# A change to a kernel

A Trainium2 kernel in raw Bass. Each change is traced through the code before it is run; then its result is given, and at the end why.

## The inputs

From the reference program:

~~~python
D_MODEL = 2048
BATCH = 1
SEQ = 128
DEPTH = 1
DEC_BATCH = 1
DEC_SEQ = 512
PAST_LEN = 128
GRID_W = 64
D_RNN = 1024
RNN_BLOCKS = 8
RNN_BS = D_RNN // RNN_BLOCKS
CONV_W = 4
CONV_LEFT = 2
LRU_C = 8.0
N_HEADS = 8
HD = 64
VD = 2 * HD
QK_W = N_HEADS * 2 * HD
ATT_W = N_HEADS * VD
Q_BLOCK = 128
ROPE_BASE = 10000.0
ROPE_AXIS_DIM = HD // 2
N_EXPERTS = 16
D_EXPERT = 1024
EC_FACTOR = 2
EPS = 1e-6
IN_COLS = 2 * D_RNN + 2 * QK_W + ATT_W + 2 * D_MODEL
SPLITS = (D_RNN, 2 * D_RNN, 2 * D_RNN + QK_W, 2 * D_RNN + 2 * QK_W, 2 * D_RNN + 2 * QK_W + ATT_W)
kernel_name = 'hybrid_diffusion_rglru_diffattn_ec'
~~~

The reference program's inputs, by name, type and shape:

~~~text
x_prompt: float32 [1, 128, 2048]
x_sample: float32 [1, 512, 2048]
cache_k: float32 [1, 1, 128, 8, 128]
cache_v: float32 [1, 1, 128, 8, 128]
state_rnn: float32 [1, 1, 2, 1024]
c: float32 [1, 2048]
c_ctx: float32 [2048]
w_mod: float32 [1, 2048, 12288]
b_mod: float32 [1, 12288]
g_pre1: float32 [1, 2048]
g_post1: float32 [1, 2048]
g_pre2: float32 [1, 2048]
g_post2: float32 [1, 2048]
w_in: float32 [1, 2048, 9216]
conv_w: float32 [1, 4, 1024]
conv_b: float32 [1, 1024]
lru_wr: float32 [1, 2, 8, 128, 128]
lru_br: float32 [1, 2, 1024]
lru_wi: float32 [1, 2, 8, 128, 128]
lru_bi: float32 [1, 2, 1024]
lru_lam: float32 [1, 2, 1024]
lam_q1: float32 [1, 64]
lam_k1: float32 [1, 64]
lam_q2: float32 [1, 64]
lam_k2: float32 [1, 64]
g_sub: float32 [1, 128]
w_a_out: float32 [1, 1024, 2048]
w_b_out: float32 [1, 1024, 2048]
w_o: float32 [1, 2048, 2048]
w_router: float32 [1, 2048, 16]
w_e_gate: float32 [1, 16, 2048, 1024]
w_e_up: float32 [1, 16, 2048, 1024]
w_e_down: float32 [1, 16, 1024, 2048]
~~~

## The kernel

This version passes the check below. Parts that the changes do not touch are left out, as marked.

~~~python
from contextlib import ExitStack
import numpy as np
import concourse.bass as bass
from concourse import mybir
F32 = mybir.dt.float32
F32R = mybir.dt.float32r
U32 = mybir.dt.uint32
ALU = mybir.AluOpType
ACT = mybir.ActivationFunctionType
AX = mybir.AxisListType
P = 128
D = 2048
N_LAT, N_CTX = 512, 128
N_TOK = N_LAT + N_CTX
TT = N_TOK // P
HALF = N_TOK // 2
KT = D // P
D_RNN = 1024
NB = D_RNN // P
# ... lines 20 to 22 left out
NE = 16
D_EXP = 1024
CAP_LAT, CAP_CTX = 2 * N_LAT // NE, 2 * N_CTX // NE
CAP = CAP_LAT + CAP_CTX
# ... lines 27 to 31 left out
NRAW = 4
NHL = 2
INC = 32
NEH = 3
NSLOT = 8
UNITS = 24
QUADS = [8, 2, 8, 8, 4, 8, NE * 6]
Q_MOD, Q_V, Q_IN, Q_GATE, Q_AB, Q_O, Q_EXP = (sum(QUADS[:i]) for i in range(7))
# ... lines 40 to 62 left out
class Own:
    def __init__(self, eng, sem):
        self.eng, self.sem, self.n, self.off = eng, sem, 0, 0
    def done(self, ins):
        ins.then_inc(self.sem, 1)
        self.n += 1
    def settle(self):
        self.eng.wait_ge(self.sem, self.n + self.off)
# ... lines 71 to 75 left out
def trunk(nc, a, out_ctx, out_lat, out_k, out_v, out_state):
    ctx = ExitStack()
    with ctx:
        base = -(-nc.sbuf_base // 64) * 64
        top = {"at": base}
        def at(name, shape, dt, offset):
            size = int(np.prod(shape[1:])) * 4
            assert offset % 32 == 0 and offset + size <= nc.sbuf_usable_end, (name, offset, size)
            return nc.alloc_sbuf_tensor_at(name, shape, dt, offset=offset)
# ... lines 85 to 92 left out
        UB = D * 4
        raw_at = area(NRAW * UB)
        raw = at("raw", [P, NRAW, D], F32, raw_at)
        split_at = area(NHL * UB)
        w_hi = at("w_hi", [P, NHL, D], F32R, split_at)
        w_lo = at("w_lo", [P, NHL, D], F32R, area(NHL * UB))
        ra, rb = area(KT * N_TOK * 4), area(KT * N_TOK * 4)
        hi = at("hi", [P, KT, N_TOK], F32R, ra)
        lo = at("lo", [P, KT, N_TOK], F32R, rb)
        ident = at("ident", [P, P], F32, area(P * 4))
# ... lines 103 to 106 left out
        stats = at("stats", [P, 64], F32, area(256))
        state_col = at("state_col", [P, 2 * NB], F32, area(64))
# ... lines 109 to 111 left out
        PLACED = {}
        def place(at0, items):
            o, made = at0, {}
            for name, shape, dt in items:
                made[name] = at(name, shape, dt, o)
                PLACED[name] = o
                o += -(-int(np.prod(shape[1:])) * 4 // 64) * 64
            assert o <= s_end, (o, s_end)
            return made
# ... lines 121 to 123 left out
        A = place(s0, [("m_rows", [P, 2, 512], F32), ("spare", [P, 3 * 1024], F32), ("junk0", [P, D], F32),
# ... lines 125 to 145 left out
        C = place(s0, [("rope", [P, 2, N_LAT], F32), ("k_turn", [P, N_LAT], F32), ("q_turn", [P, N_LAT], F32),
# ... lines 147 to 188 left out
        t_out = at("t_out", [P, TT, D], F32, s0)
        late = s0 + TT * UB + 6016
# ... lines 191 to 211 left out
        T = place(s0 + TT * D * 4, [("aff", [P, 16], F32), ("affT", [NE, N_TOK], F32), ("vals", [NE, CAP], F32),
# ... lines 213 to 220 left out
        pick = at("pick", [NE, CAP_LAT], F32, PLACED["wr"] + 768)
        rrows = at("rrows", [64, P], F32, PLACED["affT"])
        bias_in = at("bias_in", [P, 2, KT, NE], F32, s0 + 2048)
        bias_sum = at("bias_sum", [P, 2, NE], F32, s0 + 2048 + 2 * KT * NE * 4)
        assert ra == split_at + 2 * NHL * UB
        we_hi = at("we_hi", [P, NEH, D], F32R, split_at)
        we_lo = at("we_lo", [P, NEH, D], F32R, split_at + NEH * UB)
        eb = split_at + 2 * NEH * UB
        E = place(eb, [("xs", [P, D], F32), ("ye", [P, D], F32), ("hid", [P, D_EXP], F32)])
        xs_hi = at("xs_hi", [P, KT, P], F32R, eb + 20480)
        xs_lo = at("xs_lo", [P, KT, P], F32R, eb + 20480 + KT * P * 4)
        hid_hi = at("hid_hi", [P, 8, P], F32R, eb + 20480 + 2 * KT * P * 4)
        hid_lo = at("hid_lo", [P, 8, P], F32R, late + UB + 192)
        raw2_at = rb + 2 * UB
        assert eb + 20480 + 2 * KT * P * 4 + 8 * P * 4 <= raw2_at and (late + UB + 192 - eb) % (P * 4) == 0
# ... lines 236 to 247 stand in the diff
        d_v = dram("d_v", [N_TOK, D_RNN])
        d_z = dram("d_z", [KT * P, N_TOK])
        d_vec = dram("d_vec", [6, D])
        d_h2 = dram("d_h2", [N_TOK, D])
        d_f = dram("d_f", [N_TOK, D])
        raw_loaded = [sem(f"raw_loaded{i}") for i in range(2 * NRAW)]
        mod_loaded = [sem(f"mod_loaded{i}") for i in range(NMOD)]
        hi_ready = sem("hi_ready")
        lo_ready = sem("lo_ready")
        halves_used = sem("halves_used")
        phase = sem("phase")
        pool_own, dve_own, act_own = sem("pool_own"), sem("dve_own"), sem("act_own")
        par_loaded, x_loaded = sem("par_loaded"), [sem("x_loaded0"), sem("x_loaded1")]
        S = {n: sem(n) for n in (
# ... lines 262 to 281 left out
            "idx_ready", "gathered", "xsT_done", "xs_hi_done", "xs_lo_done", "silu_done", "up_half", "hid_done", "hidT_done",
            "hidT_hi", "hidT_lo", "val_set", "ye_ready", "scattered", "g2_loaded",
            "y_out", "passed", "v_free", "turns0_loaded",
            "stage_free", "g_stage_free", "k_new_free", "o_n_free", "ye_free")}
        LATER = {"state_turned": ("rows_turned", 2), "state_row": ("cols_ready", 1), "state_stored": ("c_loaded", 48),
                 "rrows_turned": ("rows3_turned", 8), "bias_in": ("lam_val", 1), "bias_out": ("lam_spread", 1),
                 "swr_ready": ("a1_ready", 4), "o_squared": ("o_sq", NH), "rcols_ready": ("prm_set", NH),
                 "rs1_sum": ("small_dve", 2 + 2 * NH), "rs1_sqrt": ("small_act", 2), "f_sqrt": ("sqrt_x", TT),
# ... lines 290 to 295 stand in the diff
        CREDIT = {"mod_used": KT, "m_row_ready": 1, "bank_taken": TT, "v_free": 1, "in_taken": 2, "stage_free": 2,
                  "gate_taken": 2, "g_stage_free": 2, "k_new_free": 1, "o_ready": 1, "o_n_free": 1, "pdT_taken": 1,
                  "mix_done": 2, "ye_ready": 4, "ye_free": 1}
        def give(eng, *names):
            for n in names:
                eng.sem_inc(S[n], CREDIT[n])
        def wait(eng, name, value):
            eng.wait_ge(S[name], value + (LATER[name][1] if name in LATER else CREDIT.get(name, 0)))
        def used(n):
            return 2 * n + 2 * NHL
        def half_of(p):
            return slice(p * 1024, (p + 1) * 1024)
        def gate_slot(j):
            return j % 2
        def split_hi(act, quad, j, fine=False, slot=None):
            quad, j = quad + j // NRAW, j % NRAW
            slot = j if slot is None else slot
            u = quad * NRAW + j
            act.wait_ge(raw_loaded[j], (quad + 1) * INC)
            for p in range(2 if fine else 1):
                act.wait_ge(halves_used, 2 * u + (p + 1 if fine else 2))
                s = half_of(p) if fine else slice(0, D)
                act.activation(w_hi[:, j % NHL, s], raw[:, slot, s], ACT.Copy).then_inc(hi_ready, 1 if fine else 2)
        def split_lo(dve, quad, j, fine=False, slot=None):
            quad, j = quad + j // NRAW, j % NRAW
            slot = j if slot is None else slot
            u = quad * NRAW + j
            for p in range(2 if fine else 1):
                dve.wait_ge(hi_ready, 2 * u + (p + 1 if fine else 2))
# ... lines 325 to 332 stand in the diff
        def exp_loads(e, k):
            return (Q_EXP * INC if k % NSLOT < NRAW else 0) + (UNITS // NSLOT * e + k // NSLOT + 1) * 16
        def by_block(x):
            return x.rearrange("p (k n) -> p k n", n=CAP)
        def exp_unit(e, k):
            return Q_EXP * NRAW + e * UNITS + k
        def exp_split_hi(act, e, k):
            first = isinstance(e, int) and e == 0 and k < NEH
            act.wait_ge(raw_loaded[k % NSLOT], exp_loads(e, k))
            act.wait_ge(halves_used, used(Q_EXP * NRAW) if first else 2 * exp_unit(e, k))
            act.activation(we_hi[:, k % NEH, :], raw_slot(k), ACT.Copy).then_inc(hi_ready, 2)
        def exp_split_lo(dve, e, k):
            dve.wait_ge(hi_ready, 2 * exp_unit(e, k) + 2)
            TTn = dve.tensor_tensor
            TTn(we_lo[:, k % NEH, :], raw_slot(k), we_hi[:, k % NEH, :].bitcast(F32), ALU.subtract
                ).then_inc(lo_ready, 2)
        def unit_wait(pe, quad, j):
            pe.wait_ge(lo_ready, 2 * NRAW + 2 * (quad * NRAW + j + 1))
        def start_loaded(eng, i):
            eng.wait_ge(raw_loaded[i % NRAW], (i // NRAW + 1) * INC)
        def v_split_hi(act, kq, fine):
            start_loaded(act, V_AT[kq])
            for p in range(2 if fine else 1):
                act.wait_ge(halves_used, 2 * (Q_V * NRAW + kq) + 2)
# ... lines 357 to 366 left out
        def change(eng, k, drained=True):
            if drained:
                eng.drain().then_inc(phase, 1)
            else:
                eng.sem_inc(phase, 1)
            eng.wait_ge(phase, 4 * k)
        def o_banks(ps_, c):
            return (5 - 3 * (c % 2), 3) if ps_ == 0 else (2 * (c % 2), 2)
        def o_bank_wait(eng, ps_, c, i):
            n = (3, 2)[ps_]
            if i < n - 1:
                eng.wait_ge(S["bank_done"], 2 * (TT - 1) + (2 * c if ps_ == 0 else 8 + c) + i + 1)
            else:
                eng.wait_ge(halves_used, used((Q_O + 4 * ps_ + c + 1) * 4))
        def o_index(ps_, c, i):
# ... lines 382 to 387 stand in the diff
            return x.rearrange("t (q j) -> t j q", j=2)
        def three(pe, out, s_hi, s_lo, m_hi, m_lo, start, stop):
            pe.matmul(out, s_lo, m_hi, start=start, stop=False)
            pe.matmul(out, s_hi, m_lo, start=False, stop=False)
            return pe.matmul(out, s_hi, m_hi, start=False, stop=stop)
        def leave(pe):
# ... lines 394 to 400 left out
        def _(sp):
            def load(quad, j, parts, lag=NRAW):
                sp.wait_ge(lo_ready, 2 * (quad * NRAW + j + 1) + 2 * (NRAW - lag))
                for dst, src in parts:
                    sp.dma_start(dst, src).then_inc(raw_loaded[j], INC // 2)
# ... lines 406 to 415 left out
            def start_load(i, parts):
                if i >= NRAW:
# ... lines 418 to 420 left out
                    else:
                        sp.wait_ge(lo_ready, 2 * NRAW + 2 * (Q_V * NRAW + n + 1))
                for dst, src in parts:
                    sp.dma_start(dst, src).then_inc(raw_loaded[i % NRAW], INC // 2)
# ... lines 425 to 476 left out
            sp.wait_ge(halves_used, used(Q_AB * 4))
            for i, ks in ((1, slice(6, NB)), (0, slice(NB, KT - 1))):
                sp.wait_ge(S[f"z_loaded{i}"], 16 + 16 * i)
                sp.wait_ge(*((S["y_stored"], NB * 16) if i else (S["o_stored"], (NH - 1) * 16)))
# ... lines 481 to 508 left out
            def expert(e):
                for k in range(UNITS):
                    u, first = exp_unit(e, k), isinstance(e, int) and k < NSLOT
                    if not first:
                        sp.wait_ge(lo_ready, 2 * u - 6)
                    elif k < NRAW:
                        sp.wait_ge(lo_ready, 2 * u + 2)
                    elif k == 4:
                        sp.wait_ge(halves_used, used(Q_EXP * 4))
                    elif k == 6:
                        sp.wait_ge(S["o_taken"], 20)
                    elif k == 7:
                        sp.wait_ge(S["h2_stored1"], 2 * 16)
                    if isinstance(e, int) and k == NSLOT:
                        sp.wait_ge(S["gathered"], 16)
                    if k < KT:
                        src = (wg, wu)[k // 8][bass.ds(e * D + k % 8 * 2 * P, 2 * P), :].rearrange(
                            "(p j) f -> p (j f)", j=2)
                    else:
                        src = wd[bass.ds(e * D_EXP + (k - KT) * P, P), :]
                    sp.dma_start(raw_slot(k), src).then_inc(raw_loaded[k % NSLOT], 16)
            expert(0)
# ... lines 531 to 538 stand in the diff
            def plain():
                pool.sem_inc(S["passed"], 1)
            def stored(done, value, free):
                pool.wait_ge(S[done], value)
                pool.sem_inc(S[free], 1)
            def flat(x):
# ... lines 545 to 558 left out
            for dst, src in loads:
                pool.dma_start(dst, src).then_inc(par_loaded, 16)
# ... lines 561 to 563 left out
            for c in range(2):
                wait(pool, "bank_taken", TT * (c + 1))
                if c == 0:
                    for t in range(TT):
                        pool.dma_start(d_f[t * P:(t + 1) * P, :], A["zero"][:]).then_inc(S["zero_stored"], 16)
# ... lines 569 to 573 left out
            def load_recurrent(h):
                pool.dma_start(C["xr"][:], d_proj[bass.ds(h * P, P), :]).then_inc(S["xr_loaded"], 16)
# ... lines 576 to 578 left out
            def load_rows(h, name, n, ready):
                pool.dma_start(C[name][:], d_proj[bass.ds((h + n) * P, P), :]).then_inc(S[ready], 16)
# ... lines 581 to 588 left out
            for u in range(32):
# ... lines 590 to 599 left out
                if u == 30:
                    pool.wait_ge(lo_ready, 2 * NRAW + 2 * (Q_IN * NRAW + 30 + 1))
# ... lines 602 to 610 left out
            pool.sem_inc(phase, 1)
# ... lines 612 to 623 left out
            def load_turned(h):
                for turned, n, ready in (("k_turn", 24, "k_loaded"), ("q_turn", 16, "q_loaded")):
                    for r in range(0, P, HD // 2):
                        pool.dma_start(C[turned][r:r + HD // 2, :],
                                       d_proj[bass.ds((h + n) * P + (r ^ (HD // 2)), HD // 2), 0:N_LAT]).then_inc(S[ready], 16)
            def head(h, last):
# ... lines 630 to 643 left out
                pool.dma_start(d_z[bass.ds(h * P, P), :], L["li0"][:]).then_inc(S["y_stored"], 16)
# ... lines 645 to 660 left out
                if not last:
                    wait(pool, "o_ready", 2 * h + 2)
                    plain()
                    pool.dma_start(d_z[bass.ds((h + 8) * P, P), :], C["o_n"][:]).then_inc(S["o_stored"], 16)
                    stored("o_stored", h * 16 + 16, "o_n_free")
            for i, (g, gain) in enumerate(((4, "g_pre2"), (2, "g_post1"), (5, "g_post2"))):
                for v in range(2):
                    sl = slice(32 * i + 16 * v, 32 * i + 16 * v + 16)
                    pool.dma_start(vec_rows[sl, :], flat(d_mod[v, g * D:(g + 1) * D])).then_inc(S["vrow_loaded"], 16)
                    pool.dma_start(gain_rows[sl, :], flat(a[gain][0])).then_inc(S["vrow_loaded"], 16)
# ... lines 671 to 676 left out
            pool.sem_inc(phase, 1)
# ... lines 678 to 691 left out
            pool.wait_ge(halves_used, used((Q_O + 4) * 4))
# ... lines 693 to 718 left out
            def gather(e):
                pool.wait_ge(S["idx_ready"], e + 1)
                plain()
                pool.indirect_dma_start(E["xs"][0:CAP, :], None, d_h2,
                                        bass.IndirectOffsetOnAxis(T["idx_e"][0:CAP, 0:1], 0)
                                        ).then_inc(S["gathered"], 16)
            def scatter(e):
                wait(pool, "ye_ready", 2 * e + 2)
                plain()
                pool.indirect_dma_start(d_f, bass.IndirectOffsetOnAxis(T["sidx"][0:CAP, 0:1], 0), E["ye"][0:CAP, :],
                                        None, compute_op=ALU.add).then_inc(S["scattered"], 16)
                stored("scattered", (e + 1) * 16, "ye_free")
            gather(0)
# ... lines 732 to 739 stand in the diff
            own = Own(act, act_own)
            r1 = A["rows1"]
            for dst, src in ((r1[0:16, :], a["c"][0]), (r1[16:32, :], a["c_ctx"])):
                act.dma_start(dst, src.rearrange("(r p) -> r p", p=P)).then_inc(S["c_loaded"], 16)
            act.dma_start(ident[:], a["ident"]).then_inc(S["c_loaded"], 16)
            act.wait_ge(S["const_set"], 1)
# ... lines 746 to 748 left out
            act.sem_inc(hi_ready, 2 * Q_V * NRAW)
# ... lines 750 to 788 left out
            act.sem_inc(phase, 1)
# ... lines 790 to 802 left out
            act.activation(A["sp_b"][:], A["sp_a"][:], ACT.Exp, scale=-1.0).then_inc(S["small_act"], 1)
# ... lines 804 to 810 left out
            for u in range(32):
# ... lines 812 to 817 left out
                act.wait_ge(halves_used, used(u + Q_IN * 4 + 1))
# ... lines 819 to 822 left out
            act.sem_inc(phase, 1)
            att = C["att"]
            def branch(k):
                brings = {0: (S["z_loaded0"], 16), 3: (S["z_loaded1"], 32), 6: (S["z_loaded1"], 48), NB: (S["z_loaded0"], 32)}
                if k == 0:
                    act.wait_ge(halves_used, used(Q_AB * 4))
# ... lines 829 to 833 left out
            def ab_second_hi(p):
                act.wait_ge(raw_loaded[1], (Q_AB + 1) * INC)
                act.wait_ge(halves_used, used(Q_AB * 4))
                act.activation(w_hi[:, 1, half_of(p)], raw[:, 1, half_of(p)], ACT.Copy).then_inc(hi_ready, 1)
            def head(h, final):
                def take(j, half):
# ... lines 840 to 842 left out
                    else:
                        act.wait_ge(halves_used, used(h * 4 + Q_GATE * 4 + j + 1))
# ... lines 845 to 861 left out
                def exps(qt):
# ... lines 863 to 867 left out
                    for c in range(2):
                        if qt < TT - 1:
                            dst, src = halves(C["probs"][:, qt % 2, c, :]), ps[:, 2 * c:2 * c + 2, 0:HALF]
                        else:
                            dst, src = C["probs"][:, qt % 2, c, 0:P], ps[:, 2 * c, 0:P]
                        i = 4 * (qt % 2) + c
                        act.activation(dst, src, ACT.Exp, scale=ATT_SCALE, bias=att[:, i:i + 1],
                                       accum_out=att[:, 8 + i:9 + i]).then_inc(S["score_exp"], 1)
# ... lines 876 to 944 left out
            act.sem_inc(phase, 1)
# ... lines 946 to 967 left out
            act.wait_ge(halves_used, used((Q_AB + 4) * 4))
            def squares(ps_, c):
                b, n = o_banks(ps_, c)
                for i in range(n):
# ... lines 972 to 977 left out
                    act.activation((junk_a, junk_b)[ps_][:], ps[:, b + i, :], ACT.Square,
                                   accum_out=stats[:, 16 + 4 * t + c:17 + 4 * t + c]).then_inc(S["o_squared"], 1)
# ... lines 980 to 993 left out
            def take_x2(q, banks, first=0):
                for g in range(first, 4):
                    ks = slice(4 * g, 4 * g + 4)
                    dst = x2T[0][:, ks, :] if q < 3 else x2T_pair[:, ks, (q - 3) * P:(q - 2) * P]
# ... lines 998 to 1005 left out
            def exp_logits(q):
                act.wait_ge(S["logit_max"], q + 1)
                act.activation(T["aff"][:], lg, ACT.Exp, bias=T["sm"][:, 1:2],
                               accum_out=T["sm"][:, 2:3]).then_inc(S["logit_exp"], 1)
# ... lines 1010 to 1052 left out
            for i in range(2):
                act.activation(aff2[:, i, :], lg2[:, i, :], ACT.Exp, bias=T["sm"][:, 2 + i:3 + i],
                               accum_out=T["sm"][:, 4 + i:5 + i]).then_inc(S["logit_exp"], 1)
            act.activation(misc[:, 4:5], eps_col, ACT.Silu)
            for k in range(NEH):
                exp_split_hi(act, 0, k)
            def take_xs(e, par):
# ... lines 1060 to 1065 stand in the diff
                    if k < UNITS:
                        exp_split_hi(act, e, k)
                    else:
                        exp_split_hi(act, e + 1, k - UNITS)
                    if k == 10:
                        act.wait_ge(halves_used, used(exp_unit(e, 8)))
                        act.activation(E["hid"][0:CAP, :].rearrange("p (b n) -> p b n", b=2), ps[0:CAP, a_:a_ + 2, :],
                                       ACT.Silu).then_inc(S["silu_done"], 1)
                    if k == 17:
                        for h in range(2):
                            act.wait_ge(S["hidT_done"], 2 * e + h + 1)
# ... lines 1077 to 1082 stand in the diff
                               ACT.Identity, scale=T["val_e"][0:CAP, :]).then_inc(S["ye_ready"], 1)
            take_xs(0, 0)
            with act.Fori(0, NE // 2 - 1) as i:
                expert(2 * i, 0, False)
# ... lines 1087 to 1115 stand in the diff
            dve.sem_inc(lo_ready, 2 * NRAW + 2 * Q_V * NRAW)
            own = Own(dve, dve_own)
            TS, TTn, STT = dve.tensor_scalar, dve.tensor_tensor, dve.scalar_tensor_tensor
            dve.memset(eps_col, EPS)
            dve.memset(mean_mat[:], 1.0 / P)
            dve.memset(A["ones_row"][:], 1.0).then_inc(S["const_set"], 1)
# ... lines 1122 to 1133 left out
            def norm_diagonal(t):
# ... lines 1135 to 1137 left out
                TS(A["diag"][:, t % 2, :], ident[:], stats[:, 16 + t:17 + t], None, ALU.mult).then_inc(S["xn_ready"], 1)
# ... lines 1139 to 1143 left out
            def mod_columns(s):
# ... lines 1145 to 1149 left out
                dst = A["cols3"][:].rearrange("p (v n) -> p v n", v=2)[:, :, n:n + 4]
# ... lines 1151 to 1157 left out
            def tokens(k):
                dve.wait_ge(S["tok_hi"], k + 1)
                TTn(lo[:, k, :], xT[:, k, :], hi[:, k, :].bitcast(F32), ALU.subtract).then_inc(S["tok_lo"], 1)
# ... lines 1161 to 1171 left out
            dve.sem_inc(phase, 1)
            def take_values(c):
                wait(dve, "v_free", c)
                for t in range(TT):
                    if t < TT - 1:
                        dve.wait_ge(S["bank_done"], c * (TT - 1) + t + 1)
                    else:
                        dve.wait_ge(halves_used, used((Q_V + c + 1) * 4))
                    dve.tensor_copy(v_stage[:, t, :], ps[:, t, :]).then_inc(S["bank_taken"], 1)
            for h in range(4):
# ... lines 1182 to 1185 left out
                if h == 3:
                    dve.sem_inc(S["mod_used"], CREDIT["mod_used"])
                    dve.sem_inc(S["m_row_ready"], 2)
# ... lines 1189 to 1194 left out
            dve.tensor_reduce(A["lams"][0:1, 0:2], A["lamp"][:], AX.X, ALU.add).then_inc(S["small_dve"], 1)
# ... lines 1196 to 1198 left out
            TS(A["lams"][0:1, 5:6], A["lams"][0:1, 4:5], LAM_INIT, None, ALU.add).then_inc(S["lam_val"], 1)
# ... lines 1200 to 1260 left out
            def mod_row2(g):
# ... lines 1262 to 1264 left out
                TTn(m, ps[0:2, 0:4, :], m, ALU.add).then_inc(S["m_row_ready"], 1)
# ... lines 1266 to 1289 left out
            def gates_lo(n):
                wait(dve, "gates_hi", 2 * n + 1)
                TTn(xc_lo[:], xc[:], xc_hi[:].bitcast(F32), ALU.subtract).then_inc(S["gates_lo"], 1)
                wait(dve, "gates_hi", 2 * n + 2)
                TTn(lw_lo[:], C["lru_w"][:], lw_hi[:].bitcast(F32), ALU.subtract).then_inc(S["gates_lo"], 1)
# ... lines 1295 to 1492 left out
            def evict(ps_, c):
                b, n = o_banks(ps_, c)
                for i in range(n):
                    t = (2 + i, i)[ps_]
                    wait(dve, "o_squared", o_index(ps_, c, i))
                    cs = slice(c * 512, (c + 1) * 512)
# ... lines 1499 to 1518 left out
            def first_norm(ps_):
                ts = ((2, 5), (0, 2))[ps_]
                sl = slice(40 + ts[0], 40 + ts[1])
                dve.tensor_reduce(stats[:, sl], stats[:, 16 + 4 * ts[0]:16 + 4 * ts[1]].rearrange("p (t c) -> p t c", c=4),
                                  AX.X, ALU.add).then_inc(S["rs1_sum"], 1)
# ... lines 1524 to 1527 left out
            sm, aff = T["sm"], T["aff"]
# ... lines 1529 to 1546 left out
            def second_shift(q):
                own.settle()
                h = even_odd(h2[:, q % 2, :])
                TTn(h, h, by_parity(shift[:]), ALU.add).then_inc(S["h2_ready"], 1)
            def logits(q):
# ... lines 1552 to 1561 left out
                TS(sm[:, 1:2], sm[:, 0:1], -1.0, None, ALU.mult).then_inc(S["logit_max"], 1)
            def affinities(q):
# ... lines 1564 to 1566 left out
                TS(aff[:], aff[:], sm[:, 3:4], None, ALU.mult).then_inc(S["aff_ready"], 1)
# ... lines 1568 to 1571 left out
            def last_affinities():
# ... lines 1573 to 1579 left out
                TS(sm[:, 2:4], sm[:, 0:2], -1.0, None, ALU.mult).then_inc(S["logit_max"], 1)
# ... lines 1581 to 1590 left out
                dve.tensor_copy(T["affT"][:, 0:2 * P], ps[0:NE, 0, 0:2 * P]).then_inc(S["affT_taken"], 1)
            def take_affinities(q):
                t = ORDER[q]
                dve.wait_ge(S["affT_done"], q + 1)
                dve.tensor_copy(T["affT"][:, t * P:(t + 1) * P], ps[0:NE, 7, 0:P]).then_inc(S["affT_taken"], 1)
# ... lines 1596 to 1614 left out
            def merge_best():
# ... lines 1616 to 1625 left out
                TTn(f, f, idxf_a[:, ::-1], ALU.add).then_inc(S["top_ready"], 1)
# ... lines 1627 to 1691 left out
            best(0, NB_, T["vals"], T["idx"], range(8), 7, 4)
# ... lines 1693 to 1695 left out
            own.done(dve.tensor_copy(T["val_t"][0:CAP, 0:NE], ps[0:CAP, 6, 0:NE]))
            own.done(dve.tensor_copy(T["idx_t"][0:CAP, 0:NE], ps[0:CAP, 7, 0:NE]))
            own.settle()
            dve.tensor_copy(T["idx_e"][0:CAP, :], T["idx_t"][0:CAP, 0:1]).then_inc(S["idx_ready"], 1)
            def take_xs(e, par):
                for g, ks in enumerate(XS_GROUPS):
                    dve.wait_ge(S["xs_hi_done"], 3 * e + g + 1)
# ... lines 1703 to 1708 stand in the diff
                    if k == NEH and not last:
                        dve.wait_ge(S["xsT_done"], 3 * e + 3)
                    if k == 12:
                        wait(dve, "ye_free", e)
                    if k == 17:
                        dve.wait_ge(S["silu_done"], e + 1)
                        for h in range(2):
                            if h == 0:
                                dve.wait_ge(S["up_half"], e + 1)
                            else:
                                dve.wait_ge(halves_used, used(exp_unit(e, KT)))
                            hid = E["hid"][0:CAP, h * 512:(h + 1) * 512]
                            TTn(hid, hid, ps[0:CAP, a_ + 2 + h, :], ALU.mult).then_inc(S["hid_done"], 1)
                        for h in range(2):
                            dve.wait_ge(S["hidT_hi"], 2 * e + h + 1)
                            TTn(hid_lo[:, 4 * h:4 * h + 4, P - CAP:], by_block(ps[:, (a_, b_)[h], 0:4 * CAP]),
                                hid_hi[:, 4 * h:4 * h + 4, P - CAP:].bitcast(F32), ALU.subtract
                                ).then_inc(S["hidT_lo"], 1)
                    if k < UNITS:
                        exp_split_lo(dve, e, k)
                    else:
                        exp_split_lo(dve, e + 1, k - UNITS)
# ... lines 1731 to 1742 stand in the diff
                   T["val_e"][0:CAP, :], None, ALU.mult).then_inc(S["ye_ready"], 1)
            for k in range(NEH):
                exp_split_lo(dve, 0, k)
            take_xs(0, 0)
            with dve.Fori(0, NE // 2 - 1) as i:
                expert(2 * i, 0, False)
# ... lines 1749 to 1776 stand in the diff
            def turn(out, in_, n=P):
                return pe.transpose(out, in_, ident[0:n, 0:n])
            pe.wait_ge(S["c_loaded"], 48)
            turn(ps[:, 7, 0:32], A["rows1"][:], 32).then_inc(S["rows_turned"], 1)
            def turn_x(t):
                pe.wait_ge(S["xn_ready"], t + 1)
# ... lines 1783 to 1809 left out
            def turn_parameters():
                pe.wait_ge(par_loaded, N_PAR * 16)
                turn(ps[:, 4, 0:48], A["rows3"][:], 48)
                turn(ps[:, 5, 0:105], A["rows2"][:], 105).then_inc(S["rows_turned"], 1)
# ... lines 1814 to 1828 left out
            pe.sem_inc(phase, 1)
            pe.wait_ge(S["xt_act"], 2 * TT)
            pe.wait_ge(S["xt_dve"], 2 * TT)
            def wide(quad, c, first_bank_free, out_sem, tok_wait):
                for kq in range(4):
# ... lines 1834 to 1846 left out
                    last.then_inc(halves_used, 2)
            def first_values(k, amid=None):
# ... lines 1849 to 1860 left out
                if k % 4 == 3:
                    last.then_inc(halves_used, 2)
# ... lines 1863 to 1917 left out
            with pe.Fori(0, 4) as g:
                for n in range(8):
                    unit_wait(pe, Q_IN + g * 2 + n // 4, n % 4)
                    for half in range(2):
                        wait(pe, "in_taken", (g * 8 + n) * 2 + half - 1)
                        last = unit_piece(n % 4, half, range(KT), 5 + half)
                        last.then_inc(*((S["in_a_done"], 1) if half == 0 else (halves_used, 2)))
                sum_mod(g)
            pe.sem_inc(phase, 1)
            wait(pe, "bank_taken", 2 * TT)
            wait(pe, "in_taken", 2 * 32)
            def mean_square(h):
                pe.wait_ge(S["o_sq"], h + 1)
                pe.matmul(ps[:, 2, :], mean_mat[:], o_sq[:, 0:N_LAT], start=True, stop=True)
                pe.matmul(ps[:, 3, 0:P], mean_mat[:], o_sq[:, N_LAT:], start=True, stop=True).then_inc(S["ms_done"], 1)
            def head(h, steps):
                def keys():
# ... lines 1935 to 1938 left out
                    turn(ps[:, 7, 0:P], C["k"][:, N_LAT:]).then_inc(S["kt_done"], 1)
# ... lines 1940 to 2009 left out
            def ab_part(j, br, banks, first=False):
# ... lines 2011 to 2023 left out
                last.then_inc(*((S["ab_a"], 1) if br == 0 else (halves_used, 2)))
# ... lines 2025 to 2029 left out
            pe.sem_inc(phase, 1)
            wait(pe, "gate_taken", 2 * 4 * NH)
            pe.wait_ge(lo_ready, 2 * NRAW + 2 * (Q_AB * NRAW + 1) + 1)
# ... lines 2033 to 2051 left out
            def o_unit(ps_, c, kq, amid=None):
# ... lines 2053 to 2055 left out
                for kk in range(4):
# ... lines 2057 to 2073 left out
                    if kk == 3:
                        last.then_inc(halves_used, 2)
# ... lines 2076 to 2111 left out
            def turn_affinities(q):
# ... lines 2113 to 2115 left out
                turn(ps[0:NE, 7, 0:P], T["aff"][:]).then_inc(S["affT_done"], 1)
# ... lines 2117 to 2136 left out
            for c in range(4):
                for kq in range(4):
                    o_unit(0, c, kq)
                    if c == 0 and kq == 3:
                        wait(pe, "mix_done", KT)
                        pe.wait_ge(S["wr_loaded"], 5 * 16)
                        turn(ps[:, 0, 0:64], rrows[:], 64).then_inc(S["rrows_turned"], 1)
# ... lines 2144 to 2168 left out
            turn(ps[0:CAP, 7, 0:NE], T["idx_f"][:], NE).then_inc(S["topT_done"], 1)
# ... lines 2170 to 2176 left out
            def expert_half(e, k, p, out, b, s_hi, s_lo, start, stop, first_bank=None):
                pe.wait_ge(lo_ready, 2 * NRAW + 2 * exp_unit(e, k) + p + 1)
# ... lines 2179 to 2183 left out
                last.then_inc(halves_used, 1)
            def expert(e, par, last_one):
                a_, b_ = 4 * par, 4 - 4 * par
                out = ps[0:CAP, :, :]
                wait(pe, "ye_ready", 2 * e - 2)
                for k in range(KT):
                    for p in range(2):
# ... lines 2191 to 2193 left out
                        expert_half(e, k, p, out, a_ + 2 * (k // 8), xs_hi[:, kt, P - CAP:], xs_lo[:, kt, P - CAP:], kt == 0, kt == KT - 1,
                                    S["up_half"] if k == KT - 1 and p == 1 else None)
                if not last_one:
                    pe.wait_ge(S["gathered"], (e + 1) * 16 + 16)
                    turn_xs(b_, range(4), False)
                for h in range(2):
                    pe.wait_ge(S["hid_done"], 2 * e + h + 1)
                    for k in range(4):
# ... lines 2202 to 2207 stand in the diff
                if not last_one:
                    turn_xs(b_, range(8, 12), True)
                    turn_xs(b_, range(12, 16), True)
                for k in range(8):
                    if k in (0, 4):
                        pe.wait_ge(S["hidT_lo"], 2 * e + k // 4 + 1)
                    for p in range(2):
                        expert_half(e, KT + k, p, out, a_ + 2 * p, hid_hi[:, k, P - CAP:], hid_lo[:, k, P - CAP:], k == 0, k == 7)
            pe.wait_ge(S["gathered"], 16)
            for ks in XS_GROUPS:
                turn_xs(0, range(ks.start, ks.stop), True)
            with pe.Fori(0, NE // 2 - 1) as i:
                expert(2 * i, 0, False)
# ... lines 2221 to 2228 stand in the diff
        "w_e_down"]
_OUTS = [(1, N_CTX, D), (1, N_LAT, D), (1, 1, N_CTX, NH, 2 * HD), (1, 1, N_CTX, NH, 2 * HD), (1, 1, 2, D_RNN)]
def kernel(**inputs):
    import concourse.bacc as bacc
    from concourse.bass_utils import run_bass_kernel_spmd
    nc = bacc.Bacc("TRN2", target_bir_lowering=False, num_devices=1)
    given = {n: np.ascontiguousarray(inputs[n]) for n in _INS}
    given["rope"] = rope_tables()
    given["ident"] = np.eye(P, dtype=np.float32)
# ... lines 2238 to 2241 left out
    outs = [nc.dram_tensor(f"out_{i}", s, F32, kind="ExternalOutput").ap() for i, s in enumerate(_OUTS)]
# ... lines 2243 to 2245 left out
~~~

## The check

Each version is built for the chip and then run in the instruction-level simulator with its race detector on. The run must end, and the outputs must be finite and agree with the reference within bounds. A version can fail by a data race, a semaphore race, a deadlock, NaN or inf, wrong values, a read of memory that it has not written, or a refusal by the build. The simulator fills memory that was never written with NaN and refuses most reads of bytes that still belong to an earlier tile. The race detector takes semaphore waits and drains, with what follows from them, as order. Queue order serves between TensorE's matmuls and transposes, except in the row-tile case below; on another engine it does not order a compute instruction's write after an earlier compute instruction's read, whatever the distance. It also counts as data races, when nothing orders them, two engines on one PSUM bank and 32-partition quadrant, reads included; two matmuls from different row tiles of one tiling mode into one bank and quadrant; and two Pool instructions in which different Q7 cores both read or both write the same 16 partitions, the cores being counted from each operand's start partition. A wait on an engine's compute instruction covers its earlier compute instructions. Most reads of SBUF or PSUM bytes last written under another tensor's name are refused, padding included.

## Change 1, to the kernel above

~~~diff
--- before.py
+++ after.py
@@ -236,12 +236,15 @@
         raw2 = at("raw2", [P, 3, D], F32, raw2_at)
         assert raw2_at + 3 * UB <= rb + KT * N_TOK * 4
         raw3 = at("raw3", [P, D], F32, late)
-        Z = place(ra, [("f", [P, TT, D], F32)])
         junk2 = at("junk2", [P, D], F32, rb)
-        gained = at("gained", [P, 3, D], F32, rb + 2 * UB)
+        gained = at("gained", [P, TT, D], F32, split_at)
+        y_split = at("y_split", [P, D], F32R, eb)
+        ramp = at("ramp", [P, N_LAT], F32, PLACED["wr"])
+        assert PLACED["swr"] == PLACED["wr"] + 1024 and PLACED["sm"] >= PLACED["wr"] + 2048
+        sel_tok = at("sel_tok", [P, N_LAT], F32R, late + UB + 192 + 8 * P * 4)
         G2 = at("G2", [P, 2, D], F32, raw_at)
         assert PLACED["idx_e"] + 64 <= late, PLACED["idx_e"] - s0 - TT * UB
-        state_rows = at("state_rows", [2 * NB, P], F32, rb + UB)
+        state_rows = at("state_rows", [2 * NB, P], F32, PLACED["affT"])
         ps = ctx.enter_context(nc.psum_tensor("ps", [P, 8, 512], F32))
         d_mod = dram("d_mod", [2, 6 * D])
         d_proj = dram("d_proj", [72 * P, N_TOK])
@@ -290,6 +293,8 @@
                  "y_done": ("x2_ready", TT + 2), "pdT_hi": ("tok_hi", KT), "v_hi": ("mod_summed", 4), "v_lo": ("tok_lo", KT),
                  "qk_hi": ("xt_act", 2 * TT), "qk_lo": ("xt_dve", 2 * TT),
                  "part_taken": ("xt_act", 2 * TT + 2 * NH), "logit_summed": ("xt_dve", 2 * TT + 2 * NH),
+                 "y_hi": ("silu_done", NE), "y_lo": ("hidT_lo", 2 * NE), "f_summed": ("hidT_done", 2 * NE),
+                 "f_gained": ("val_set", NE), "f_half": ("up_half", NE),
                  "gates_hi": ("row_act", 8), "gates_lo": ("small_dve", 2)}
         for name, (early, _) in LATER.items():
             S[name] = S[early]
@@ -325,8 +330,16 @@
                 s = half_of(p) if fine else slice(0, D)
                 dve.tensor_tensor(w_lo[:, j % NHL, s], raw[:, slot, s], w_hi[:, j % NHL, s].bitcast(F32),
                                   ALU.subtract).then_inc(lo_ready, 1 if fine else 2)
+        F_UNIT = KT + 2
+        LAST = NE - 1
+        TAIL = (0, 1, 2, TT - 1, 3)
+        def f_slot(t):
+            return raw_slot(F_UNIT + t)
         def f_loaded(t):
-            return raw_loaded[t], (Q_EXP * INC if t < NRAW else 0) + (UNITS // NSLOT * NE + 1) * 16
+            j = (F_UNIT + t) % NSLOT
+            return raw_loaded[j], (Q_EXP * INC if j < NRAW else 0) + (UNITS // NSLOT * NE + 1) * 16
+        def unit_left(eng, k):
+            eng.wait_ge(lo_ready, 2 * NRAW + 2 * (exp_unit(LAST, k) + 1))
         def raw_slot(k):
             j = k % NSLOT
             return raw[:, j, :] if j < NRAW else (raw2[:, 1, :], raw2[:, 2, :], raw3[:], raw2[:, 0, :])[j - NRAW]
@@ -382,6 +395,8 @@
             return 3 * c + i + 1 if ps_ == 0 else 12 + 2 * c + i + 1
         def halves(tile):
             return tile.rearrange("p (a n) -> p a n", a=2)
+        def blocks(x):
+            return x.rearrange("p (b n) -> p b n", b=4)
         def even_odd(x):
             return x.rearrange("t (j q) -> t j q", j=2)
         def by_parity(x):
@@ -531,8 +546,26 @@
             with sp.Fori(1, NE) as e:
                 expert(e)
             for v in range(2):
-                sp.wait_ge(lo_ready, 2 * NRAW + 2 * (exp_unit(NE - 1, KT + v) + 1))
+                unit_left(sp, KT + v)
                 sp.dma_start(G2[:, v, :], row(d_vec[4 + v:5 + v, :])).then_inc(S["g2_loaded"], 16)
+            sp.wait_ge(S["scattered"], LAST * 16)
+            for t in range(TT - 1):
+                unit_left(sp, F_UNIT + t)
+                sp.dma_start(f_slot(t), d_f[t * P:(t + 1) * P, :]).then_inc(f_loaded(t)[0], 16)
+            wait(sp, "state_row", 1)
+            sp.dma_start(out_state[0, 0].rearrange("d (b p) -> (d b) p", p=P), state_rows[:]
+                         ).then_inc(S["state_stored"], 16)
+            unit_left(sp, F_UNIT + TT - 1)
+            sp.wait_ge(S["scattered"], NE * 16)
+            sp.dma_start(f_slot(TT - 1), d_f[N_LAT:N_TOK, :]).then_inc(f_loaded(TT - 1)[0], 16)
+            for i, t in enumerate(TAIL):
+                for p in range(2 if i == TT - 1 else 1):
+                    wait(sp, "y_done", i + p + 1)
+                    s = half_of(p) if i == TT - 1 else slice(0, D)
+                    dst = out_lat[0, t * P:(t + 1) * P, s] if t < TT - 1 else out_ctx[0][:, s]
+                    sp.dma_start(dst, gained[:, t, s]).then_inc(S["y_out"], 16)
+            sp.wait_ge(S["y_out"], (TT + 1) * 16)
+            wait(sp, "state_stored", 16)
         @block.gpsimd
         def _(pool):
             give(pool, "v_free", "stage_free", "g_stage_free", "k_new_free", "o_n_free", "ye_free")
@@ -732,8 +765,10 @@
             with pool.Fori(0, NE - 1) as e:
                 gather(e + 1)
                 scatter(e)
-            scatter(NE - 1)
-            change(pool, 5, False)
+            wait(pool, "ye_ready", 2 * LAST + 2)
+            plain()
+            pool.indirect_dma_start(d_f, bass.IndirectOffsetOnAxis(T["sidx"][0:CAP_CTX, 0:1], 0), E["ye"][0:CAP_CTX, :],
+                                    None, compute_op=ALU.add).then_inc(S["scattered"], 16)
         @block.scalar
         def _(act):
             give(act, "in_taken", "gate_taken")
@@ -1060,6 +1095,16 @@
                 for g, ks in enumerate(XS_GROUPS):
                     act.wait_ge(S["xsT_done"], 3 * e + g + 1)
                     act.activation(xs_hi[:, ks, P - CAP:], by_block(ps[:, 4 * par + 1 + g, 0:(ks.stop - ks.start) * CAP]), ACT.Copy).then_inc(S["xs_hi_done"], 1)
+            def last_rows(e, a_):
+                act.wait_ge(S["val_set"], e + 1)
+                for p in range(2):
+                    act.wait_ge(halves_used, used(exp_unit(e, UNITS)) - 1 + p)
+                    for c in (2 * p, 2 * p + 1):
+                        act.activation(y_split[0:CAP_LAT, c * 512:(c + 1) * 512], ps[0:CAP_LAT, a_ + c, :], ACT.Identity,
+                                       scale=T["val_e"][0:CAP_LAT, :]).then_inc(S["y_hi"], 1)
+                    act.activation(E["ye"][0:CAP_CTX, half_of(p)].rearrange("p (b n) -> p b n", b=2),
+                                   ps[CAP_LAT:CAP, a_ + 2 * p:a_ + 2 * p + 2, :], ACT.Identity,
+                                   scale=T["val_e"][CAP_LAT:CAP, :]).then_inc(S["ye_ready"], 1)
             def expert(e, par, last):
                 a_, b_ = 4 * par, 4 - 4 * par
                 for k in range(NEH, UNITS + (0 if last else NEH)):
@@ -1077,6 +1122,9 @@
                             act.activation(hid_hi[:, 4 * h:4 * h + 4, P - CAP:], by_block(ps[:, (a_, b_)[h], 0:4 * CAP]), ACT.Copy).then_inc(S["hidT_hi"], 1)
                     if k == 19 and not last:
                         take_xs(e + 1, 1 - par)
+                if last:
+                    last_rows(e, a_)
+                    return
                 act.wait_ge(halves_used, used(exp_unit(e, UNITS)))
                 act.wait_ge(S["val_set"], e + 1)
                 act.activation(E["ye"][0:CAP, 0:1024].rearrange("p (b n) -> p b n", b=2), ps[0:CAP, a_:a_ + 2, :],
@@ -1087,29 +1135,25 @@
                 expert(2 * i + 1, 1, False)
             expert(NE - 2, 0, False)
             expert(NE - 1, 1, True)
-            change(act, 5)
-            for t in range(TT):
-                act.dma_start(Z["f"][:, t, :], d_f[t * P:(t + 1) * P, :]).then_inc(f_loaded(t)[0], 16)
             act.activation(misc[:, 4:5], eps_col, ACT.Sqrt)
-            for t in range(TT):
-                act.wait_ge(*f_loaded(t))
-                if t:
+            for i, t in enumerate(TAIL):
+                if t < TT - 1:
+                    wait(act, "f_summed", t + 1)
+                    f = ps[:, 4 * (t % 2):4 * (t % 2) + 4, :]
+                else:
+                    act.wait_ge(*f_loaded(t))
+                    f = blocks(f_slot(t))
+                if i:
                     own.settle()
-                own.done(act.activation(junk2[:], Z["f"][:, t, :], ACT.Square, accum_out=stats[:, t:t + 1]))
-                own.settle()
+                    own.done(act.activation(blocks(junk2[:]), f, ACT.Square, accum_out=stats[:, t:t + 1]))
+                    own.settle()
+                else:
+                    for p in range(2):
+                        act.activation(junk2[:, half_of(p)].rearrange("p (b n) -> p b n", b=2), f[:, 2 * p:2 * p + 2, :],
+                                       ACT.Square, accum_out=stats[:, 5 * p:5 * p + 1]).then_inc(S["f_half"], 1)
+                    wait(act, "f_half", 3)
                 act.activation(stats[:, 8 + t:9 + t], stats[:, t:t + 1], ACT.Sqrt, bias=eps_col, scale=1.0 / D
                                ).then_inc(S["f_sqrt"], 1)
-            for t in range(TT):
-                for p in range(2 if t == TT - 1 else 1):
-                    wait(act, "y_done", t + p + 1)
-                    s = half_of(p) if t == TT - 1 else slice(0, D)
-                    dst = out_lat[0, t * P:(t + 1) * P, s] if t < TT - 1 else out_ctx[0][:, s]
-                    act.dma_start(dst, Z["f"][:, t, s]).then_inc(S["y_out"], 16)
-            wait(act, "state_row", 1)
-            act.dma_start(out_state[0, 0].rearrange("d (b p) -> (d b) p", p=P), state_rows[:]
-                          ).then_inc(S["state_stored"], 16)
-            act.wait_ge(S["y_out"], (TT + 1) * 16)
-            wait(act, "state_stored", 16)
         @block.vector
         def _(dve):
             give(dve, "m_row_ready", "pdT_taken", "bank_taken", "o_ready", "mix_done", "ye_ready")
@@ -1703,6 +1747,20 @@
                     TTn(xs_lo[:, ks, P - CAP:], by_block(ps[:, 4 * par + 1 + g, 0:(ks.stop - ks.start) * CAP]),
                         xs_hi[:, ks, P - CAP:].bitcast(F32), ALU.subtract
                         ).then_inc(S["xs_lo_done"], 1)
+            def select_rows(step):
+                one, mine = T["sm"][:, 6:7], T["sm"][:, 7:8]
+                if step == 0:
+                    own.done(dve.memset(one, 1.0))
+                elif step == 1:
+                    own.settle()
+                    ones = one.to_broadcast([P, N_LAT])
+                    own.done(dve.tensor_tensor_scan(ramp[:], ones, ones, -1.0, ALU.mult, ALU.add))
+                elif step == 2:
+                    for r in range(2):
+                        own.done(dve.tensor_copy(mine[CAP_LAT * r:CAP_LAT * (r + 1), :], T["idx_t"][0:CAP_LAT, LAST:NE]))
+                else:
+                    own.settle()
+                    TS(sel_tok[:], ramp[:], mine, None, ALU.is_equal)
             def expert(e, par, last):
                 a_, b_ = 4 * par, 4 - 4 * par
                 for k in range(NEH, UNITS + (0 if last else NEH)):
@@ -1731,12 +1789,27 @@
                     if k == NEH and not last:
                         dve.tensor_copy(T["idx_e"][0:CAP, :], T["idx_t"][0:CAP, bass.ds(e + 1, 1)]
                                         ).then_inc(S["idx_ready"], 1)
+                    if last and k in (5, 7, 9, 11):
+                        select_rows((5, 7, 9, 11).index(k))
+                    if last and k == 19:
+                        wait(dve, "state_turned", 1)
+                        dve.tensor_copy(state_rows[:], ps[0:16, b_ + 3, 0:P]).then_inc(S["state_row"], 1)
+                    if k == 12 and last:
+                        dve.tensor_copy(T["sidx"][0:CAP_CTX, :], T["idx_t"][CAP_LAT:CAP, e:e + 1])
+                    elif k == 12:
+                        dve.tensor_copy(T["sidx"][0:CAP, :], T["idx_t"][0:CAP, bass.ds(e, 1)])
                     if k == 12:
-                        dve.tensor_copy(T["sidx"][0:CAP, :], T["idx_t"][0:CAP, bass.ds(e, 1)])
                         dve.tensor_copy(T["val_e"][0:CAP, :], T["val_t"][0:CAP, bass.ds(e, 1)]
                                         ).then_inc(S["val_set"], 1)
                     if k == 19 and not last:
                         take_xs(e + 1, 1 - par)
+                if last:
+                    for c in range(4):
+                        wait(dve, "y_hi", c + 1)
+                        cs = slice(c * 512, (c + 1) * 512)
+                        STT(y_split[CAP_LAT:2 * CAP_LAT, cs], ps[0:CAP_LAT, a_ + c, :], T["val_e"][0:CAP_LAT, :],
+                            y_split[0:CAP_LAT, cs].bitcast(F32), ALU.mult, ALU.subtract).then_inc(S["y_lo"], 1)
+                    return
                 dve.wait_ge(S["val_set"], e + 1)
                 dve.wait_ge(halves_used, used(exp_unit(e, UNITS)))
                 TS(E["ye"][0:CAP, 1024:].rearrange("p (b n) -> p b n", b=2), ps[0:CAP, a_ + 2:a_ + 4, :],
@@ -1749,28 +1822,34 @@
                 expert(2 * i + 1, 1, False)
             expert(NE - 2, 0, False)
             expert(NE - 1, 1, True)
-            change(dve, 5)
             dve.wait_ge(S["g2_loaded"], 32)
-            def gain(t):
-                dve.wait_ge(*f_loaded(t))
-                if t >= 3:
-                    wait(dve, "y_done", t - 2)
-                own.done(TTn(gained[:, t % 3, :], Z["f"][:, t, :], G2[:, int(t == TT - 1), :], ALU.mult))
-            def result(t):
-                wait(dve, "f_sqrt", t + 1)
+            def gain(i, t):
+                if i == 0:
+                    for p in range(2):
+                        wait(dve, "f_half", p + 1)
+                        if p:
+                            TTn(stats[:, 0:1], stats[:, 0:1], stats[:, 5:6], ALU.add).then_inc(S["f_half"], 1)
+                        last = TTn(gained[:, t, half_of(p)].rearrange("p (b n) -> p b n", b=2), ps[:, 2 * p:2 * p + 2, :],
+                                   G2[:, 0, half_of(p)].rearrange("p (b n) -> p b n", b=2), ALU.mult)
+                elif t < TT - 1:
+                    wait(dve, "f_sqrt", i + 1)
+                    last = TTn(blocks(gained[:, t, :]), ps[:, 4 * (t % 2):4 * (t % 2) + 4, :], blocks(G2[:, 0, :]), ALU.mult)
+                else:
+                    dve.wait_ge(*f_loaded(t))
+                    last = TTn(gained[:, t, :], f_slot(t), G2[:, 1, :], ALU.mult)
+                last.then_inc(S["f_gained"], 1)
+                wait(dve, "f_gained", i + 1)
+            def result(i, t):
+                wait(dve, "f_sqrt", i + 1)
                 own.done(dve.reciprocal(stats[:, 16 + t:17 + t], stats[:, 8 + t:9 + t]))
                 own.settle()
-                for p in range(2 if t == TT - 1 else 1):
-                    s = half_of(p) if t == TT - 1 else slice(0, D)
-                    STT(Z["f"][:, t, s], gained[:, t % 3, s], stats[:, 16 + t:17 + t], t_out[:, t, s], ALU.mult, ALU.add
+                for p in range(2 if i == TT - 1 else 1):
+                    s = half_of(p) if i == TT - 1 else slice(0, D)
+                    STT(gained[:, t, s], gained[:, t, s], stats[:, 16 + t:17 + t], t_out[:, t, s], ALU.mult, ALU.add
                         ).then_inc(S["y_done"], 1)
-            gain(0)
-            for t in range(TT):
-                if t + 1 < TT:
-                    gain(t + 1)
-                result(t)
-            wait(dve, "state_turned", 1)
-            dve.tensor_copy(state_rows[:], ps[0:16, 0, 0:P]).then_inc(S["state_row"], 1)
+            for i, t in enumerate(TAIL):
+                gain(i, t)
+                result(i, t)
         @block.tensor
         def _(pe):
             pe.sem_inc(halves_used, 2 * NHL + 2 * Q_V * NRAW)
@@ -2202,6 +2281,9 @@
                         last = turn(ps[:, (a_, b_)[h], k * CAP:(k + 1) * CAP],
                                     E["hid"][0:CAP, (4 * h + k) * P:(4 * h + k + 1) * P], CAP)
                     last.then_inc(S["hidT_done"], 1)
+                    if h == 0 and last_one:
+                        wait(pe, "ye_ready", 2 * e)
+                        turn(ps[0:16, b_ + 3, 0:P], state_col[:]).then_inc(S["state_turned"], 1)
                     if h == 0 and not last_one:
                         turn_xs(b_, range(4, 6), True)
                         turn_xs(b_, range(6, 8), False)
@@ -2221,8 +2303,24 @@
                 expert(2 * i + 1, 1, False)
             expert(NE - 2, 0, False)
             expert(NE - 1, 1, True)
-            change(pe, 5)
-            turn(ps[0:16, 0, 0:P], state_col[:]).then_inc(S["state_turned"], 1)
+            for t in range(TT - 1):
+                b = 4 * (t % 2)
+                pe.wait_ge(*f_loaded(t))
+                if t == 0:
+                    wait(pe, "state_row", 1)
+                if t == 1:
+                    wait(pe, "y_lo", 4)
+                    wait(pe, "ye_ready", 2 * NE)
+                if t >= 2:
+                    wait(pe, "f_gained", t - 1)
+                for c in range(4):
+                    pe.matmul(ps[:, b + c, :], ident[:], f_slot(t)[:, c * 512:(c + 1) * 512], start=True, stop=False)
+                for c in range(4):
+                    if t == 0:
+                        wait(pe, "y_lo", c + 1)
+                    last = pe.matmul(ps[:, b + c, :], sel_tok[:, t * P:(t + 1) * P], y_split[:, c * 512:(c + 1) * 512],
+                                     start=False, stop=True)
+                last.then_inc(S["f_summed"], 1)
 _INS = ["x_prompt", "x_sample", "cache_k", "cache_v", "state_rnn", "c", "c_ctx", "w_mod", "b_mod", "g_pre1", "g_post1",
         "g_pre2", "g_post2", "w_in", "conv_w", "conv_b", "lru_wr", "lru_br", "lru_wi", "lru_bi", "lru_lam", "lam_q1",
         "lam_k1", "lam_q2", "lam_k2", "g_sub", "w_a_out", "w_b_out", "w_o", "w_router", "w_e_gate", "w_e_up",
~~~

### Trace

1. Hunks in order.
- Allocations: `Z` goes; `gained` becomes [P,5,D] at `split_at`; `y_split` at `eb`, `ramp` at `wr`, `sel_tok` after `hid_lo`; `state_rows` moves to `affT`.
- LATER: five aliases, on `silu_done`, `hidT_lo`, `hidT_done`, `val_set`, `up_half`.
- Helpers: `f_slot`, `f_loaded`, `unit_left`, `TAIL`, `blocks`.
- SP: loads `d_f` into raw slots, stores state and results.
- Pool: the last scatter covers 16 context rows; `change(5)` goes.
- ACT: `last_rows`, new square and sqrt loop, DMAs removed.
- DVE: `select_rows`, state copy, low halves, reordered gain and result.
- PE: state transpose moved; identity plus selection matmuls in banks 0-7.

2. Placement. UB is 8192. `ra = split_at+4UB` with 5 UB of length, so `rb = split_at+9UB` and `eb = split_at+6UB`. `gained` takes `split_at` to +5UB: all of `we_hi` and two slots of `we_lo`. Is PE still reading those? The first gain follows `f_half`, which follows `f_summed`, which PE signals after every expert matmul. `junk2` at `rb` covers parts of `xs_hi` and `xs_lo`, also finished by then. `y_split` covers exactly `E["xs"]`; `hid` starts 2UB later. The transposes of xs for expert 15 run in expert 14, so ACT writes there long after them. Whether other tensors sit on `sel_tok` is in left-out lines; its writer is in expert 15, and `at` asserts the end of space.

3. Raw slots. `F_UNIT=18`, so t=0..4 use slots 2..6: raw 2, raw 3, raw2[1], raw2[2], raw3. The last units there are 18..22. `unit_left(sp, F_UNIT + t)` waits for `8+2*(unit+1)`, the count after the low split, and the low split waits for the high one. G2 occupies slots 0 and 1, after units 16 and 17. `f_loaded` wants (3*16+1)*16 = 784, plus the offset for slots below 4: one load beyond the 48 of each slot. The slot read by name `raw`/`raw2`/`raw3` is written under that name.

4. Could the `d_f` reads race with the scatters? SP waits `LAST*16` = 240, that is scatters 0..14; Pool waits for 240 itself in `stored` before the sixteenth, so no other increment can meet it early. The sixteenth uses `idx_t[CAP_LAT:CAP]`, 16 context rows. It may overlap the loads of rows 0..511, but touches rows 512..639 only. The context tile waits for `NE*16`. The actual bytes are disjoint; a detector that charged the whole `d_f` to an indirect DMA would object, and the printed lines do not say that it does.

5. Selection values. `ones` scan from -1.0: -1*1+1=0, then 1, up to 511. `mine` holds `idx_t[0:64,15]` on partitions 0-63 and again on 64-127. Each producer is counted by `own.done`, each consumer follows `own.settle`. `ramp` needs 2048 bytes, and the asserted `sm >= wr+2048` keeps it off `sm`. Columns 6 and 7 of `sm` are above the printed uses (up to 5); its width is left out. `sel_tok` is then 1 where the token matches, on both halves. The matmul sums hi rows and lo rows for K=128, giving val*y. Is the lo sign right? STT is ps*val - hi, so hi+lo = val*y. The F32R outputs are written by ACT and DVE, so rounding takes place at the write.

6. Eviction for e=15, `a_=4`. `used(...)-1+p`: with p=0, the first half of unit 23 is done, so banks 4,5 are complete while PE writes 6,7. ACT reads bank 4+c partitions 0-63, then increments `y_hi`; DVE reads that bank after. ACT's context read of banks 4,5 is partitions 64-79, quadrant 2, while DVE is in quadrants 0,1: the PSUM page of the Trainium skill says different quadrants of a bank do not collide. `val_e` reaches DVE through `y_hi`, since ACT waits `val_set`. `ye` is free because DVE waits `ye_free` 15 before `val_set`; the same wait guards `sidx`. ACT gives two `ye_ready`, as ACT and DVE did before, so Pool's `2*LAST+2` is met.

7. State. PE transposes into bank 3 after `ye_ready` 30, when expert 14's banks 0-3 have been evicted. DVE copies at k=19. PE's t=0 waits `state_row` before banks 0-3 are rewritten. Can this cycle? The transpose precedes the second hidT group, which DVE needs at k=17; its own wait is on expert 14 alone. No cycle. `state_rows` is fully written before SP reads it, and `affT` was last read before the experts.

8. Tail banks. t=0 writes 0-3, t=1 writes 4-7 after `y_lo` 4 and `ye_ready` 32, so all ACT and DVE reads of 4-7 are over. t=2 waits `f_gained` 1, t=3 `f_gained` 2. For t=0, ACT squares banks 0,1 and signals; DVE reads 0,1 while ACT reads 2,3; DVE takes 2,3 after the second signal. For t=1,2,3 DVE waits `f_sqrt`, later than ACT's square. So no pair of engines shares a bank. The fp32 identity matmul starts each bank, and the selection matmul accumulates with `start=False`; the four groups sit in separate banks.

9. Counts. `f_half` starts at 16 PE increments; ACT adds two, DVE adds the third only after seeing two, and ACT waits for 3. That order is forced. `f_gained` starts at 16 `val_set`, `y_lo` at 32, `f_summed` at 32, `y_hi` at 16: each matches the per-expert increments. ACT's first sqrt reads `stats[:,0]` after DVE's sum. `junk2` at i=1 follows that same wait, later ones follow `own.settle`. Result i waits `f_sqrt` i+1 and writes `gained` in place after `f_gained` i+1.

10. Removed drain. `change(5)` had ordered `misc[:,4:5]` and the phase ends. The earlier Silu write of `misc` is covered by ACT's many later waits on PE, which depend on later ACT results. All printed participants drop the phase together. SP's final waits: `y_done` reaches 6, `y_out` 96, `state_stored` 64; every producer lies ahead of them without needing SP again, except the loads that SP issues first. The context load needs `scattered` 256, from Pool, which needs only ACT.

11. Forecast. No fault is found. The riskiest new access is the lat-row read of `d_f` beside the last context scatter, closed by `T["idx_t"][CAP_LAT:CAP, e:e + 1]` together with `sp.wait_ge(S["scattered"], LAST * 16)`. The remaining doubts are left-out widths and overlays around `sm` and `sel_tok`. A pass is expected.

Verdict before the run: it passes the check (chance of passing: 80 in 100).

### Result

The version passed the check. It also gave the right result on a Trainium2 chip.

## Why change 1 passed

A near version failed with a data race:

~~~text
PsumBankConflict: PSUM bank conflict (core 0): Activation READ(ps) and the earlier DVE READ(ps) both use PSUM bank 0, partitions 0-31, and nothing orders them: the earlier instruction is DVE instruction #1869 and engine Activation is only synchronized with DVE instructions through #1868.
Prior Instruction I-6341 : DVE TensorTensor wait:S[hidT_done]>=33 out=[dt.float32@gained_203_set:[[10240, 128], [1, 2048]]] in=[dt.float32@ps_set:[[4096, 128], [1, 2048]], dt.float32@G2_207_set:[[4096, 128], [1, 2048]]] op=AluOpType.mult  update:S[dve_own]++1
[cut]
~~~

From that version to this one (the hunks that bear on the fault; 3 others are left out):

~~~diff
--- before.py
+++ after.py
@@ -295,5 +295,5 @@
                  "part_taken": ("xt_act", 2 * TT + 2 * NH), "logit_summed": ("xt_dve", 2 * TT + 2 * NH),
                  "y_hi": ("silu_done", NE), "y_lo": ("hidT_lo", 2 * NE), "f_summed": ("hidT_done", 2 * NE),
-                 "f_gained": ("val_set", NE),
+                 "f_gained": ("val_set", NE), "f_half": ("up_half", NE),
                  "gates_hi": ("row_act", 8), "gates_lo": ("small_dve", 2)}
         for name, (early, _) in LATER.items():
@@ -1146,6 +1146,11 @@
                 if i:
                     own.settle()
-                own.done(act.activation(blocks(junk2[:]), f, ACT.Square, accum_out=stats[:, t:t + 1]))
-                own.settle()
+                    own.done(act.activation(blocks(junk2[:]), f, ACT.Square, accum_out=stats[:, t:t + 1]))
+                    own.settle()
+                else:
+                    for p in range(2):
+                        act.activation(junk2[:, half_of(p)].rearrange("p (b n) -> p b n", b=2), f[:, 2 * p:2 * p + 2, :],
+                                       ACT.Square, accum_out=stats[:, 5 * p:5 * p + 1]).then_inc(S["f_half"], 1)
+                    wait(act, "f_half", 3)
                 act.activation(stats[:, 8 + t:9 + t], stats[:, t:t + 1], ACT.Sqrt, bias=eps_col, scale=1.0 / D
                                ).then_inc(S["f_sqrt"], 1)
@@ -1819,14 +1824,20 @@
             expert(NE - 1, 1, True)
             dve.wait_ge(S["g2_loaded"], 32)
-            def gain(t):
-                if t < TT - 1:
-                    wait(dve, "f_summed", t + 1)
-                    f = ps[:, 4 * (t % 2):4 * (t % 2) + 4, :]
+            def gain(i, t):
+                if i == 0:
+                    for p in range(2):
+                        wait(dve, "f_half", p + 1)
+                        if p:
+                            TTn(stats[:, 0:1], stats[:, 0:1], stats[:, 5:6], ALU.add).then_inc(S["f_half"], 1)
+                        last = TTn(gained[:, t, half_of(p)].rearrange("p (b n) -> p b n", b=2), ps[:, 2 * p:2 * p + 2, :],
+                                   G2[:, 0, half_of(p)].rearrange("p (b n) -> p b n", b=2), ALU.mult)
+                elif t < TT - 1:
+                    wait(dve, "f_sqrt", i + 1)
+                    last = TTn(blocks(gained[:, t, :]), ps[:, 4 * (t % 2):4 * (t % 2) + 4, :], blocks(G2[:, 0, :]), ALU.mult)
                 else:
                     dve.wait_ge(*f_loaded(t))
-                    f = blocks(f_slot(t))
-                own.done(TTn(blocks(gained[:, t, :]), f, blocks(G2[:, int(t == TT - 1), :]), ALU.mult))
-                own.settle()
-                dve.sem_inc(S["f_gained"], 1)
+                    last = TTn(gained[:, t, :], f_slot(t), G2[:, 1, :], ALU.mult)
+                last.then_inc(S["f_gained"], 1)
+                wait(dve, "f_gained", i + 1)
             def result(i, t):
                 wait(dve, "f_sqrt", i + 1)
@@ -1838,5 +1849,5 @@
                         ).then_inc(S["y_done"], 1)
             for i, t in enumerate(TAIL):
-                gain(t)
+                gain(i, t)
                 result(i, t)
         @block.tensor
~~~

The place most easily broken is the first tail tile, where ACT squares and DVE multiplies the same `ps` banks 0-3. The rule comes from the check and the PSUM page of the skill: two engines on one bank and quadrant collide, reads included.

In the near version both engines were released by `f_summed`. The message names a DVE `TensorTensor` with `wait:S[hidT_done]>=33`, which is `f_summed` 1 (offset 32), reading 2048 `ps` elements (banks 0-3) and writing `gained`. ACT read bank 0 with nothing after DVE #1868 to order it. The ACT instruction is likely the `ACT.Square`; the message does not name it.

This version replaces that wait. For `i == 0` ACT squares two banks at a time and increments `f_half`. DVE's `wait(dve, "f_half", p + 1)` lets it take banks 0,1 only after ACT has left them, while ACT is on 2,3. For tiles 1, 2 and 3, `wait(dve, "f_sqrt", i + 1)` puts DVE after the square. PE's `wait(pe, "f_gained", t - 1)` then covers both readers before banks are rewritten. The context tile is read from SBUF, where the rule does not apply.

The trace in hindsight. The forecast was right. Step 8 decided it: it orders ACT and DVE bank by bank in the tail, exactly the near version's fault.

Step 5 is false in "Each producer is counted by `own.done`, each consumer follows `own.settle`": `TS(sel_tok[:], ...)` has no `own.done`, and its consumer is PE, ordered by `wait(pe, "y_lo", c + 1)` on later DVE instructions.

Step 10 is false in "Pool, which needs only ACT": the 32 `ye_ready` include 15 from DVE for experts 0-14, and ACT itself waits on DVE's `val_set` and PE's `halves_used`. No cycle follows.

The width of `sm`, overlays at `sel_tok`, and the last reads of `affT` rested on left-out lines. The pass settles these for this check, as it does the doubt over the indirect DMA's footprint.

To carry over. When two engines begin reading one matmul result straight from PSUM, check that a wait orders them on each bank and quadrant; a shared wait on the producer leaves two reads that collide.
